# A change to a kernel

A Trainium2 kernel in raw Bass. Each change is traced through the code before it is run; then its result is given, and at the end why.

## The inputs

From the reference program:

~~~python
D_MODEL = 1024
BATCH = 1
SEQ = 256
DEPTH = 2
HEAD_DIM = 64
N_HEADS_A = 8
N_HEADS_B = 8
N_KV_B = 2
GQA_GROUP = N_HEADS_B // N_KV_B
DILATED_BRANCHES = ((128, 1), (512, 4), (2048, 16))
SWA_WINDOW = 128
BLK = 128
ROPE_THETA = 10000.0
D_FF = 3584
N_EXPERTS = 8
TOP_K = 2
RMS_EPS = 1e-5
WIDTH_A = N_HEADS_A * HEAD_DIM
WIDTH_B = N_HEADS_B * HEAD_DIM
KV_WIDTH_B = N_KV_B * HEAD_DIM
MIX_WIDTH = WIDTH_A + WIDTH_B
IN_SIZES = (WIDTH_A, WIDTH_A, WIDTH_A, WIDTH_B, KV_WIDTH_B, KV_WIDTH_B)
IN_WIDTH = sum(IN_SIZES)
IN_SPLITS = tuple(int(c) for c in np.cumsum(IN_SIZES)[:-1])
N_DENSE = (DEPTH + 1) // 2
N_MOE = DEPTH // 2
DEPTH_2 = 1
CTX_LEN = 256
GRID_W = 64
N_HEADS = 8
D_ATTN = N_HEADS * 2 * HEAD_DIM
D_HYENA = D_MODEL
SHORT_CONV = 3
FILTER_EMB = 33
FILTER_ORDER = 64
DECAY_TARGET = 1e-2
FAST_DECAY_PCT = 0.3
SLOW_DECAY_PCT = 1.5
D_FF_2 = 2816
Q_BLOCK = 128
N_MOD = 9
N_PROJ = 3 * D_HYENA + 3 * D_ATTN + 2 * D_MODEL
EPS = 1e-6
_drawn_inputs = setup_inputs
def setup_inputs(seed=0):
    out = dict(first_inputs(seed))
    for name, value in second_inputs(seed + 1).items():
        if name != "x":
            out[name + "_2"] = value
    return out
def setup_inputs(seed=0):
    import zlib
    import numpy as np
    out = dict(_drawn_inputs(seed))
    spreads = {}
    factors = {'mix_norm_a': 3.757,
     'mix_norm_b': 3.913,
     'sinks': 4.783,
     'ffn_norm': 3.191,
     'final_norm': 2.795,
     'b_ada_2': 3.733,
     'norm_g_2': 4.8,
     'hy_conv_b_2': 36.881,
     'filt_b1_2': 4.479,
     'filt_b2_2': 4.377,
     'filt_b3_2': 3.135,
     'filt_freq_2': 8.0,
     'lambda_k1_2': 24.632,
     'subln_g_2': 64.0,
     'lambda_q2_2': 3.835,
     'lambda_k2_2': 6.613}
    for name, (base, spread) in spreads.items():
        noise = np.random.default_rng([zlib.crc32(name.encode()), seed]).standard_normal(out[name].shape)
        drawn = base * np.exp(spread * noise) if base else spread * noise
        out[name] = jnp.asarray(drawn.astype(out[name].dtype))
    for name, factor in factors.items():
        out[name] = (out[name] * factor).astype(out[name].dtype)
    return out
~~~

## The kernel

This version passes the check below. Parts that the changes do not touch are left out, as marked.

~~~python
import math
from contextlib import ExitStack
import numpy as np
import concourse.bass as bass
from concourse import mybir
F32 = mybir.dt.float32
F32R = mybir.dt.float32r
I32 = mybir.dt.int32
U32 = mybir.dt.uint32
ALU = mybir.AluOpType
ACT = mybir.ActivationFunctionType
X = mybir.AxisListType.X
P = 128
SEQ = 256
D = 1024
KC = D // P
TILES = SEQ // P
# ... lines 18 to 21 left out
NE = 8
# ... lines 23 to 36 left out
def shape_constants():
# ... lines 38 to 59 left out
    first = {k: v for k, v in parts.items()}
    parts = {}
    half = HD // 2
# ... lines 63 to 71 left out
    tt = t[:, None]
# ... lines 73 to 100 left out
    def pack(ps):
        at, cols, off = {}, [], 0
# ... lines 103 to 109 left out
def build(nc, t, out, AT1, N1, AT2, N2):
    ctx = ExitStack()
    with ctx:
        def sb(name, shape, dt=F32):
            return ctx.enter_context(nc.sbuf_tensor(name, shape, dt))
        def sem(name):
            return ctx.enter_context(nc.semaphore(name))
# ... lines 117 to 126 left out
        xn = sb("xn", [P, TILES, D])
# ... lines 128 to 143 left out
        rout = sb("rout", [P, KC, NE])
        sg = sb("sg", [P, 2, FB])
        hh = sb("hh", [P, 2, FB])
        ss = sb("ss", [P, 4])
        std = sb("std", [P, 4])
        rr = sb("rr", [P, 4])
        posi = sb("posi", [P, TILES], I32)
        posf = sb("posf", [P, TILES])
        cosT = sb("cosT", [P, TILES, HD])
        sinT = sb("sinT", [P, TILES, HD])
        small = sb("small", [P, 512])
        idx8 = sb("idx8", [P, TILES, 8], U32)
# ... lines 156 to 161 stand in the diff
        with nc.sbuf_tensor("arenaR", [P, AR_N], F32R) as arenaR:
            pass
        with nc.sbuf_tensor("xs", [P, 2, KC, SEQ], F32R) as xs:
            pass
        SHARED = 2 * KC * P + TILES * P * 3 + TILES * NE
        sb("below", [P, SHARED])
        xgs = sb("xgs", [P, 2, KC, P], F32R)
        As = sb("As", [P, 2, 2, KC // 2, BW], F32R)
        Bs = sb("Bs", [P, FB // P, 2, D], F32R)
        hds = sb("hds", [P, 2, 2, FB // P, P], F32R)
        f32 = lambda v: v.bitcast(F32)
        def ar(off, *shape):
            n = int(np.prod(shape))
            assert off + n <= AR_N, (off, n)
            v = arena[:, off:off + n]
            if len(shape) == 1:
                return v
            if len(shape) == 2:
                return v.rearrange("p (a b) -> p a b", a=shape[0])
            return v.rearrange("p (a b c) -> p a b c", a=shape[0], b=shape[1])
        vec_row = arow[:, :, :].rearrange("p w n -> p (w n)")
        qkT = ar(0, 14, SEQ)
        S = [ar(3584, 4, 384), ar(5120, 4, 384)]
# ... lines 185 to 198 left out
        xgT = ar(0, KC, P)
        ye = arenaR[:, 1024:1024 + D], hTR[:, 0:4, :].rearrange("p k n -> p (k n)")
        sel = ar(2048, TILES, P)
# ... lines 202 to 207 stand in the diff
        H0 = 5120 + N2
        hs, hd, ha = ar(H0, TILES, D), ar(H0 + 2048, TILES, D), ar(H0 + 4096, TILES, D)
        flt = ar(H0 + 6144, 1024)
        decay = ar(H0 + 6144 + 1024, D)
        H0 -= D
        x0T, uT = ar(H0, KC, SEQ), ar(H0 + 2048, KC, SEQ)
        utok = ar(H0 + 4096, TILES, D)
        Y = ar(H0 + 6144, 4, D)
        assert H0 + 6144 + 4096 <= AR_N
        YH = ar(0, TILES, D)
        V2 = ar(2048, 4, D)
        qT2 = ar(6144 + 256, KC, SEQ)
# ... lines 220 to 243 left out
        ps = ctx.enter_context(nc.psum_tensor("ps", [P, 8, 512], F32))
        def k1(name):
            o, n = AT1[name]
            return c1[:, o:o + n]
# ... lines 248 to 250 left out
        ident = k1("ident")
        ones = k1("ones")
        ident_in, consts_in, vecs_in, ctx_in, rows_in, pos_in = (sem(n) for n in ("ident_in", "consts_in", "vecs_in", "ctx_in", "rows_in", "pos_in"))
        x_in = [sem(f"x_in{tt}") for tt in range(TILES)]
        c2_in, w4_in, filt_in, rope2_in = (sem(n) for n in ("c2_in", "w4_in", "filt_in", "rope2_in"))
        A_full = [[sem(f"A_full{s}{h}") for h in range(2)] for s in range(2)]
        B_full = [sem(f"B_full{s}") for s in range(2)]
        A_lo_free = sem("A_lo_free")
        tile_done = sem("tile_done")
        vt_done, vt_copied, c_silu = sem("vt_done"), sem("vt_copied"), sem("c_silu")
        row_copied, spread, spread_copied, gain_in, pool_step, mods_ready = (sem(n) for n in ("row_copied", "spread", "spread_copied", "gain_in", "pool_step", "mods_ready"))
        act_step, dve_step = sem("act_step"), sem("dve_step")
        ang_ready, table_ready = sem("ang_ready"), sem("table_ready")
        x_ready, x_tile, eps_ready = sem("x_ready"), sem("x_tile"), sem("eps_ready")
        pn_std, pn_xn, pn_tp, pn_hi, pn_lo = (sem(n) for n in ("pn_std", "pn_xn", "pn_tp", "pn_hi", "pn_lo"))
        nrm_std, nrm_xn, nt_tp, nt_act, nt_dve = (sem(n) for n in ("nrm_std", "nrm_xn", "nt_tp", "nt_act", "nt_dve"))
        pj_act, pj_dve = sem("pj_act"), sem("pj_dve")
        silu_done, h_ready, tp_done, hdT_ready, down_done, acc_free = (sem(n) for n in ("silu_done", "h_ready", "tp_done", "hdT_ready", "down_done", "acc_free"))
        A_high, A_split = sem("A_high"), sem("A_split")
        B_high, B_low = sem("B_high"), sem("B_low")
        hd_high = sem("hd_high")
        xs_high, xs_split, xr_high, xr_split, xg_high, xg_split = (sem(n) for n in ("xs_high", "xs_split", "xr_high", "xr_split", "xg_high", "xg_split"))
        gcol_ready = sem("gcol_ready")
        rope_ready, qt_tp, qt_act, qt_dve = (sem(n) for n in ("rope_ready", "qt_tp", "qt_act", "qt_dve"))
        sc_done, nm_ready, e_ready, p_ready = (sem(n) for n in ("sc_done", "nm_ready", "e_ready", "p_ready"))
# ... lines 276 to 281 stand in the diff
        z_used, ut_tp, ut_copied, u_mm, y_ready, i_mm, i_used = (sem(n) for n in ("z_used", "ut_tp", "ut_copied", "u_mm", "y_ready", "i_mm", "i_used"))
        lam_ready, sl_sq, sl_std = sem("lam_ready"), sem("sl_sq"), sem("sl_std")
        s2_mm, s2_max, s2_exp, s2_p, s2_tp, s2_pt, s2_pv, s2_o = (sem(n) for n in ("s2_mm", "s2_max", "s2_exp", "s2_p", "s2_tp", "s2_pt", "s2_pv", "s2_o"))
        gates_open = sem("gates_open")
        y_mixed = sem("y_mixed")
        y_high = sem("y_high")
        xh_high, xh_low, z_first, i_lin, u_high, u_split = (sem(n) for n in ("xh_high", "xh_low", "z_first", "i_lin", "u_high", "u_split"))
        o_scaled, ot_tp, ot_hi, ot_lo = (sem(n) for n in ("o_scaled", "ot_tp", "ot_hi", "ot_lo"))
        wo_std, x_mixed, pn_plain, fin_std, x_out = (sem(n) for n in ("wo_std", "x_mixed", "pn_plain", "fin_std", "x_out"))
        out_done = sem("out_done")
        a, b, s, f, ja, jd, q, xc = 0, 0, 0, 0, 0, 0, 0, 0
        ph = {}
        A_LANDED, TILES_THROUGH, landed, through = [], [], [[0, 0], [0, 0]], 0
# ... lines 295 to 303 left out
        def proj(name, nb, tiles=2, by="both", split=False):
# ... lines 305 to 310 left out
        def ffn(name, nb, times=1, loads=2):
# ... lines 312 to 355 left out
        PN, at = {}, dict(std=0, xn=0, tp=0, hi=0, lo=0)
# ... lines 357 to 376 left out
        def pairs(eng, nb, first=0, straight=False):
# ... lines 378 to 390 left out
        def blocks(eng, nb, body, head=1):
# ... lines 392 to 404 left out
        def ffn_count(p, T, e, i, u, tt, back=0):
            return e * (2 * p["nb"]) + i * 4 + (2 * u + (tt + 1) * (2 // T) - 2 * back + p["s"])
        def thru(p, T, e, i, u, tt, back=0):
# ... lines 408 to 420 left out
            def done(self, ins):
                ins.then_inc(self.sm, 1)
                self.n += 1
                self.eng.wait_ge(self.sm, self.n)
        block = ctx.enter_context(nc.Block())
        @block.sync
        def _(sp):
            w2d = lambda ap: ap.rearrange("(k p) n -> p k n", p=P)
            def half_free(a, h):
# ... lines 430 to 433 left out
                else:
                    sp.wait_ge(tile_done, TILES_THROUGH[a - 2])
            def load_A(a, n, w, width=BW, first=0):
                v = w2d(w)
                for h in range(2):
# ... lines 439 to 441 left out
                    sp.dma_start(ringA[:, a % 2, sl, 0:width], v[:, sl, bass.ds(n * BW + first, width)]).then_inc(A_full[a % 2][h], 16)
# ... lines 443 to 448 left out
            def load_ffn(p, wg, wu, wd, e=0, ring=None, also=None):
                nb = p["nb"]
                vd = wd.rearrange("(k p) n -> p k n", p=P)
                def A(n, i, u):
                    a0 = p["a"] + u
                    for h in range(2):
                        if isinstance(i, int) and i == 0 and a0 - 2 not in SPLIT:
                            half_free(a0, h)
                        else:
                            sp.wait_ge(A_split, e * (2 * nb) + i * 4 + (2 * (p["q"] + u) - 3 + h))
                        sl = slice(4 * h, 4 * h + 4)
                        sp.dma_start(ringA[:, a0 % 2, sl, 0:FB], w2d(wg)[:, sl, bass.ds(n * FB, FB)]).then_inc(A_full[a0 % 2][h], 16)
                        sp.dma_start(ringA[:, a0 % 2, sl, FB:BW], w2d(wu)[:, sl, bass.ds(n * FB, FB)]).then_inc(A_full[a0 % 2][h], 16)
                def B(n, i, u):
                    b0 = p["b"] + u
                    v = e * nb + i * 2 + (b0 - 1)
                    if started(v):
                        sp.wait_ge(B_low, v)
                    sp.dma_start(ringB[:, b0 % 2, :, :], vd[:, bass.ds(n * 2, 2), :]).then_inc(B_full[b0 % 2], 16)
# ... lines 468 to 478 left out
                with sp.Fori(2, nb // 2) as i:
# ... lines 480 to 482 left out
                    B(i * 2, i, 0)
                m = nb // 2
                if nb % 2:
                    A(nb - 1, m, 0)
                    B(nb - 2, m - 1, 1)
                    B(nb - 1, m, 0)
                else:
                    B(nb - 1, m - 1, 1)
            def load_experts(p, wg, wu, wd):
                nb = p["nb"]
# ... lines 493 to 499 stand in the diff
                        sl = slice(4 * h, 4 * h + 4)
                        sp.dma_start(ringA[:, a0 % 2, sl, :], w2d((wg, wu)[u](e))[:, sl, bass.ds(i * BW, BW)]).then_inc(A_full[a0 % 2][h], 16)
                def B(e, i, u):
                    n, b0 = i * 2 + u, p["b"] + u
                    v = e * nb + i * 2 + (b0 - 1)
# ... lines 505 to 523 stand in the diff
                    ("c_2", 8), ("c_ctx_2", 8), ("hy_bias_2", 8)]
            at = 0
            for tt in range(TILES):
                sp.dma_start(x[:, tt, :], t["x"][tt * P:(tt + 1) * P, :]).then_inc(x_in[tt], 16)
            sp.dma_start(c1[:, 0:P], t["const1"][:, 0:P]).then_inc(ident_in, 16)
            for n, r in rows:
                sp.dma_start(vst[at:at + r, 0, :], t[n].rearrange("(r q) -> r q", q=P)).then_inc(vecs_in, 16)
                at += r
# ... lines 532 to 571 left out
            sp.dma_start(xn[0:64, :, :].rearrange("p a b -> p (a b)"), t["filt_w4_2"]).then_inc(w4_in, 16)
# ... lines 573 to 593 left out
        def _(pe):
            mm = nc.tensor.matmul
            tr = nc.tensor.transpose
# ... lines 597 to 612 left out
            def turn_rows(nm, tt, hf):
                p = PN[nm]
                pe.wait_ge(pn_xn, p["xn"] + (2 * hf + tt if p["mixed"] else tt) + 1)
# ... lines 616 to 618 left out
            def rows_split(nm, tt, hf):
                pe.wait_ge(pn_lo, PN[nm]["lo"] + rows_at(nm, tt, hf) + 1)
            def project_split(p, nm, after):
                nb, T = p["nb"], p["tiles"]
# ... lines 623 to 625 left out
                for n in range(nb):
                    a0 = p["a"] + n
                    cols = FB if nb % 2 and n == nb - 1 else BW
                    for tt in range(T):
# ... lines 630 to 644 left out
                        m.then_inc(tile_done, 1)
            def project(p, lhs, bank=lambda u, tt: 4 + 2 * u + tt, last_cols=BW, between=None):
                nb, T = p["nb"], p["tiles"]
# ... lines 648 to 650 left out
                for n, i, u in pairs(pe, nb, straight=not p["ja"]):
                    a0 = p["a"] + u
                    cols = last_cols if nb % 2 and isinstance(n, int) and n == nb - 1 else BW
                    for tt in range(T):
# ... lines 655 to 662 left out
                        m.then_inc(tile_done, 1)
                    if between and n == 0:
                        between()
            def feed(p, lhs, T, e=0, ready=None, xsm=None, after=None, head=1, leads=True, drains=True, rows=None, turns_free=None):
                nb = p["nb"]
                def gu_rows():
                    for tt in range(T):
                        for h in range(2):
# ... lines 671 to 676 left out
                            if h == 1:
                                m.then_inc(tile_done, 1)
# ... lines 679 to 683 left out
                def gu(i, u, h):
                    a_ = e * (2 * nb) + i * 4 + (2 * (p["q"] + u) + h + 1)
                    for tt in range(T):
# ... lines 687 to 698 left out
                        if h == 1:
                            m.then_inc(tile_done, 2 // T)
# ... lines 701 to 711 left out
                def down(i, u, tts=range(T), weights=None):
                    first = isinstance(i, int) and i == 0 and u == 0
# ... lines 714 to 750 left out
            def gate_or_up(e, i, u, h, T, lhs, ready, rows_split_):
                for tt in range(T):
# ... lines 753 to 766 left out
                    if h == 1:
                        m.then_inc(tile_done, 2 // T)
# ... lines 769 to 780 left out
            def down_part(e, i, u, T, weights=None, qs=range(2)):
                first = isinstance(i, int) and i == 0 and u == 0
                for tt in range(T):
# ... lines 784 to 788 left out
                    for q in qs:
                        for n, (l, r) in enumerate(((0, 0), (0, 1), (1, 0))):
                            for half in range(2):
                                m = mm(ps[:, 4 + 2 * tt + half, :], hds[:, u if T == 1 else tt, l, q, :], (Bs[:, q, r, :] if weights is None else weights[r][:, q, :])[:, half * 512:(half + 1) * 512],
                                       start=first and q == 0 and n == 0, stop=q == 1 and n == 2, skip_group_check=True)
                    if 1 in qs:
                        m.then_inc(down_done, 2 // T)
            def all_tokens(e):
                def body(i, u, last):
                    for h in range(2):
                        gate_or_up(e, i, u, h, 2, split_stream, 1, xr_split)
                    if u:
                        for part in range(2):
# ... lines 802 to 816 stand in the diff
                    pe.wait_ge(acc_free, e + (moe["f"] + 1))
                    if not isinstance(e, int) or e < NE - 1:
                        pe.wait_ge(xg_ready, 2 * e + 4)
                final = isinstance(e, int) and e == NE - 1
                if final != bool(tt):
                    pe.wait_ge(added, 2 * e + tt)
                bank = 2 if final and tt else 6
# ... lines 824 to 827 left out
            def expert(e):
                first, final = isinstance(e, int) and e == 0, isinstance(e, int) and e == NE - 1
                def after(n):
                    if n in (2, 3) and not first:
                        scatter(e - 1, n - 2)
                    if n == NB1 - 2:
                        pe.wait_ge(selg_ready, e + 1)
                        for tt in range(TILES):
# ... lines 836 to 842 stand in the diff
                    if not lead:
                        turn_part(e, i - 1, u, 1)
                    gate_or_up(e, i, u, 1, 1, lambda l, tt, k: xgs[:, l, k, :], 2 * e + 1, xg_split)
                    if last and final:
# ... lines 847 to 858 left out
            def spread_row(n, bank=1):
# ... lines 860 to 868 left out
                else:
                    for q, (g, who) in enumerate(GATE_OF[m]):
                        pe.wait_ge(spread_copied, units_before(n) + q)
                        mm(ps[:, bank, :], k1("pick")[:, who * P:(who + 1) * P], arow[:, n % 2, :], start=True, stop=True).then_inc(spread, 1)
            def modulation(n, bank=1):
# ... lines 874 to 885 left out
                m.then_inc(tile_done, 1)
            def heads(l):
# ... lines 888 to 919 left out
                def values(g, js=range(4)):
                    gi = 4 * l + g
                    if gi:
                        pe.wait_ge(o_done, gi)
# ... lines 924 to 1001 left out
            def logits(tt):
                pe.wait_ge(pn_hi, PN["ffn1"]["hi"] + tt + 1)
                pe.wait_ge(pn_lo, PN["ffn1"]["lo"] + tt + 1)
# ... lines 1005 to 1015 left out
            before, c0 = k1("before"), 2 * NE
# ... lines 1017 to 1020 left out
                last = mm(ps[:, 0, c0 + 2 * NE:c0 + 3 * NE], ones, chosen[:, tt, :], start=tt == 0, stop=tt == TILES - 1)
            last.then_inc(slot_mm, 1)
            spread_row(16, 5)
# ... lines 1024 to 1030 stand in the diff
                expert(NE - 1)
                idle_products(2)
                for tt in range(TILES):
                    scatter(NE - 1, tt)
            with pe.Else():
                with pe.Fori(0, NE - 1) as e:
# ... lines 1037 to 1042 left out
            def x_rows_out(n):
                if n == 1:
                    pe.wait_ge(x_ready, XR["moe"])
                if n in (2, 3):
                    pe.wait_ge(pn_hi, PN["ff0x"]["hi"] + n - 1)
                    pe.wait_ge(pn_lo, PN["ff0x"]["lo"] + n - 1)
            feed(ph["ff0c"], lambda l, tt, k: split_c[l][:, k, tt * P:(tt + 1) * P], 2, ready=2 * ph["ff0c"]["xc"] + 1, xsm=xs_split, head=2, drains=False, after=x_rows, turns_free=x_rows_out)
            feed(ph["ff0x"], lambda l, tt, k: split_x[l][:, k, tt * P:(tt + 1) * P], 2, ready=2 * ph["ff0x"]["xc"] + 1, xsm=xs_split, leads=False)
            def context_tile(q):
# ... lines 1052 to 1061 left out
                m.then_inc(tile_done, 1)
# ... lines 1063 to 1129 left out
            for n in range(6):
                for h in range(2):
# ... lines 1132 to 1134 left out
                    for j in range(4):
# ... lines 1136 to 1142 left out
                        if h:
                            m.then_inc(tile_done, 1)
# ... lines 1145 to 1168 left out
            def project_late(p, first, lhs):
                for n in range(p["nb"]):
                    G = first + n
                    for h in range(2):
# ... lines 1173 to 1175 left out
                        for tt in range(TILES):
                            if h == 0 and G >= 4:
                                pe.wait_ge(*((pj_dve, ph["hyo"]["jd"] + G - 3) if tt else (pj_act, ph["hyo"]["ja"] + G - 3)))
                            m = products(p, n, h, ps[:, (2 * G + tt) % 8, :], tt, lhs)
                            if h:
                                m.then_inc(tile_done, 1)
# ... lines 1182 to 1209 left out
            def gates_part(n):
# ... lines 1211 to 1217 left out
                if half:
                    m.then_inc(tile_done, 1)
# ... lines 1220 to 1251 left out
            for n in range(2):
                for h in range(2):
                    weights_split(p, n, h)
                    for tt in range(TILES):
# ... lines 1256 to 1258 left out
                        if h:
                            m.then_inc(tile_done, 1)
# ... lines 1261 to 1266 left out
            for n, h, tt in ((0, 0, 0), (0, 0, 1), (0, 1, 0), (1, 0, 0), (1, 1, 0), (0, 1, 1), (1, 0, 1), (1, 1, 1)):
# ... lines 1268 to 1274 left out
                if h:
                    m.then_inc(tile_done, 1)
# ... lines 1277 to 1281 left out
            for hf in range(2):
                turn_rows("ff1", 0, hf)
            feed(ph["ff1"], split_stream, 2, rows="ff1")
        @block.gpsimd
# ... lines 1286 to 1291 stand in the diff
                last = G.tensor_tensor(modT[:, j, :, :], modT[:, j, :, :], vcol[:, 2, 8 * m:8 * m + 8].unsqueeze(2).broadcast_to([P, KC, 2]), ALU.add)
            ch.done(last)
            for j in range(3):
                for who in range(2):
                    ch.done(G.tensor_scalar(adaS[:, j, who, :], modT[:, 2 * j + 1, :, who], 1.0, None, ALU.add))
# ... lines 1297 to 1302 stand in the diff
                pool.dma_start(vec_row, t["b_ada_2"][bias * D:(bias + 1) * D].partition_broadcast(P)).then_inc(gain_in, 16)
                pool.wait_ge(gain_in, 32 * w + 16)
                for g in rows_:
                    ch.done(G.tensor_tensor(gateG[:, g, :], gateG[:, g, :], vec_row, ALU.add))
                pool.dma_start(vec_row, t["norm_g_2"][gain * D:(gain + 1) * D].partition_broadcast(P)).then_inc(gain_in, 16)
                for g in rows_:
                    ch.done(G.tensor_scalar(gateG[:, g, :], gateG[:, g, :], fac, None, ALU.mult))
                pool.wait_ge(gain_in, 32 * w + 32)
                for g in rows_:
                    ch.done(G.tensor_tensor(gateG[:, g, :], gateG[:, g, :], vec_row, ALU.mult))
                pool.sem_inc(mods_ready, 1)
        @block.scalar
        def _(act):
# ... lines 1316 to 1362 left out
            def late_high(p, n, h):
                a0 = p["a"] + n
                if not (p["name"] == "wo" and n == 1):
                    act.wait_ge(*((tile_done, TILES_THROUGH[a0 - 1]) if h else (A_lo_free, a0)))
# ... lines 1367 to 1372 left out
            def copy_out(p, dst, func=ACT.Copy, last_cols=BW, bank=lambda u, tt: 4 + 2 * u + tt, straight=True):
                nb, T = p["nb"], p["tiles"]
                for n, i, u in pairs(act, nb, straight=straight):
                    cols = last_cols if nb % 2 and isinstance(n, int) and n == nb - 1 else BW
                    for tt in range(0, T, 2 if p["by"] == "both" else 1):
                        act.wait_ge(tile_done, i * (2 * T) + (u * T + tt + 1 + p["td"]))
                        A(dst(tt, n, cols), ps[:, bank(u, tt), 0:cols], func).then_inc(pj_act, 1)
            def A_parts(p, e, i, u, h, fresh=False):
# ... lines 1381 to 1385 left out
                else:
                    act.wait_ge(tile_done, e * (2 * p["nb"]) + i * 4 + TILES_THROUGH[p["a"] + u - 1])
                A(As[:, h, 0, :, :], ringA[:, (p["a"] + u) % 2, 4 * h:4 * h + 4, :], ACT.Copy).then_inc(A_high, 1)
            def x_parts(src, c, high=xs_high):
# ... lines 1390 to 1392 left out
                else:
                    act.wait_ge(pn_hi, PN["ffn1"]["hi"] + 2)
                for h in range(2):
                    A(xs[:, 0, 4 * h:4 * h + 4, :], src[:, 4 * h:4 * h + 4, :], ACT.Copy).then_inc(high, 1)
            def feed(p, T, e=0, ahead=False, head=1, leads=True, drains=True, before=None, within=None, split_rows=None):
# ... lines 1398 to 1405 left out
                def body(i, u, last):
# ... lines 1407 to 1421 left out
                    for tt in range(T):
                        act.wait_ge(tile_done, thru(p, T, e, i, u, tt))
# ... lines 1424 to 1448 left out
            def modulation(n, bank=1):
                act.wait_ge(tile_done, ADA[n][1])
# ... lines 1451 to 1453 left out
            def unit_high(e, i, u, h):
# ... lines 1455 to 1458 left out
                else:
                    act.wait_ge(tile_done, e * (2 * NB1) + i * 4 + TILES_THROUGH[p["a"] + u - 1])
# ... lines 1461 to 1469 left out
            def gate_silu(e, i, T):
                p = ph["moe"]
                for tt in range(T):
                    act.wait_ge(tile_done, thru(p, T, e, i, 0, tt))
# ... lines 1474 to 1509 left out
            def expert(e):
                first, final = isinstance(e, int) and e == 0, isinstance(e, int) and e == NE - 1
                def before(n):
                    if n == 0 and final:
                        act.wait_ge(gathered, 2 * NE)
# ... lines 1515 to 1561 left out
            for l in range(2):
# ... lines 1563 to 1566 left out
                else:
                    act.wait_ge(tile_done, p["td"])
# ... lines 1569 to 1588 left out
                for n in range(5):
                    cols = FB if n == 4 else BW
                    act.wait_ge(tile_done, p["td"] + 2 * n + 1)
# ... lines 1592 to 1691 left out
            with act.If(act.value_load(most[0:1, 0:1], min_val=0, max_val=SEQ) < CAP + 1):
# ... lines 1693 to 1695 left out
                with act.Fori(1, NE - 1) as e:
                    expert(e)
                expert(NE - 1)
            with act.Else():
                act.wait_ge(pn_lo, PN["ffn1"]["lo"] + 2)
                x_parts(hT, None, xr_high)
                with act.Fori(0, NE - 1) as e:
                    all_tokens(e)
                all_tokens(NE - 1)
                for h in range(2):
                    context_high(h)
            def acc_squares(nm, *turned):
                act.wait_ge(*turned)
                act.wait_ge(down_done, ph[nm]["s"] + 2 * NB2)
                squares(lambda tt: ps[:, 4 + 2 * tt:6 + 2 * tt, :].rearrange("p a b -> p (a b)"), 1, 1e-6)
            def x_rows(n):
# ... lines 1712 to 1714 left out
                if n in (2, 3):
                    tt = n - 2
                    scale, shift = mod_cols(0, 0)
                    act.wait_ge(pn_tp, PN["ff0x"]["tp"] + 2 * tt + 1)
# ... lines 1719 to 1721 left out
                if n == 3:
                    act.wait_ge(pn_hi, PN["ff0x"]["hi"] + 2)
                    act.wait_ge(pn_lo, PN["ff0x"]["lo"] + 2)
# ... lines 1725 to 1742 left out
            def context_out(q):
                n, tt = q // 2, q % 2
                act.wait_ge(tile_done, ph["kvc"]["td"] + q + 1)
# ... lines 1746 to 1783 left out
            for n in range(6):
# ... lines 1785 to 1788 left out
                for c in range(4 * n, 4 * n + 4):
                    act.wait_ge(tile_done, ph["z"]["td"] + c + 1)
# ... lines 1791 to 1806 left out
            for nm, n in LATE[6:14]:
# ... lines 1808 to 1810 left out
                act.wait_ge(tile_done, p["td"] + 2 * n + 1)
# ... lines 1812 to 1832 left out
            for n in range(16):
# ... lines 1834 to 1843 left out
                if n % 2:
                    tile, p = n // 2, ph["gt2"]
                    act.wait_ge(tile_done, p["td"] + tile + 1)
# ... lines 1847 to 1852 left out
            def out_high(at, hf, **kw):
                for tt in range(TILES):
                    act.wait_ge(ot_tp, at + 2 * hf + tt + 1)
# ... lines 1856 to 1872 left out
            def mixed_first(tt):
                act.wait_ge(tile_done, p["td"] + 2 * tt + 1)
                ch.done(A(fnrow[:, 0:BW], ps[:, 4 + tt, :], ACT.Square, accum_out=ss[:, tt:tt + 1]))
                ch.done(A(std[:, 2 + tt:3 + tt], ss[:, tt:tt + 1], ACT.Identity, scale=1.0 / D, bias=epsc[1e-6]))
            def mixed_root(tt):
                act.wait_ge(tile_done, p["td"] + 2 * tt + 2)
# ... lines 1879 to 1881 left out
            def split_rows(tt):
                sl = slice(tt * P, (tt + 1) * P)
                act.wait_ge(pn_tp, PN["ff1"]["tp"] + 2 * tt + 2)
# ... lines 1885 to 1910 left out
        def _(dve):
# ... lines 1912 to 1940 left out
            def tile_scale(nm, tt, src, nth, sl=slice(0, D), j=None):
# ... lines 1942 to 1945 left out
                V.tensor_scalar(tokens(nm)[:, tt, sl], src[:, tt, sl], rr[:, j:j + 1], None, ALU.mult).then_inc(pn_xn, 1)
# ... lines 1947 to 1967 left out
            def copy_out(p, dst, last_cols=BW, bank=lambda u, tt: 4 + 2 * u + tt):
                nb, T = p["nb"], p["tiles"]
                for n, i, u in pairs(dve, nb, straight=True):
                    cols = last_cols if nb % 2 and n == nb - 1 else BW
                    for tt in range(1, T, 2):
                        dve.wait_ge(tile_done, n * T + tt + 1 + p["td"])
                        V.tensor_copy(dst(tt, n, cols), ps[:, bank(u, tt), 0:cols]).then_inc(pj_dve, 1)
            def add_out(p, n, tt):
                dve.wait_ge(tile_done, 2 * n + tt + 1 + p["td"])
# ... lines 1977 to 2042 left out
            def gate_times_up(e, i, T):
                p = ph["moe"]
                for tt in range(T):
                    dve.wait_ge(silu_done, ffn_count(p, T, e, i, 1, tt))
                    dve.wait_ge(tile_done, thru(p, T, e, i, 1, tt))
# ... lines 2048 to 2059 left out
            def one_hot(e, n, gated):
                flat = lambda v: v[:, bass.ds(e, 1), :].rearrange("p o t -> p (o t)")
                pcol, gcol = (small[:, 346:348], small[:, 348:350]) if gated else (small[:, 350:352], small[:, 352:354])
                V.tensor_copy(pcol, flat(slots))
                V.tensor_copy(gcol, flat(gates)).then_inc(col_ready, 1)
                dve.wait_ge(col_ready, n)
                for tt in range(TILES):
                    if gated:
                        last = V.tensor_scalar(selg[:, tt, :], k1("iota"), pcol[:, tt:tt + 1], gcol[:, tt:tt + 1], ALU.is_equal, ALU.mult)
# ... lines 2069 to 2074 stand in the diff
                    g = vcol[:, 0, 24 + 4 * half:28 + 4 * half].unsqueeze(2).broadcast_to([P, 4, P])
                    V.tensor_tensor(xgT[:, 4 * half:4 * half + 4, :], ps[:, 6 + half, :].rearrange("p (k s) -> p k s", k=4), g, ALU.mult).then_inc(xg_ready, 1)
            def add(e, tt):
                dve.wait_ge(mixed_back, 2 * e + (tt + 1))
                b = 2 if tt and isinstance(e, int) and e == NE - 1 else 6
                V.tensor_tensor(x[:, tt, :], x[:, tt, :], ps[:, b:b + 2, :].rearrange("p a b -> p (a b)"), ALU.add).then_inc(added, 1)
                dve.wait_ge(added, 2 * e + (tt + 1))
# ... lines 2082 to 2084 left out
            def expert(e):
                first, final = isinstance(e, int) and e == 0, isinstance(e, int) and e == NE - 1
                def after(n):
                    if n in (0, 1) and final:
# ... lines 2089 to 2101 stand in the diff
                    lead = first and isinstance(i, int) and i == 0
                    nxt = (i + 1, 0) if u else (i, 1)
                    if isinstance(i, int) and i == 1 and u == 0 and not first:
                        y_low(e - 1)
# ... lines 2106 to 2109 left out
                    if isinstance(i, int) and i == 2 and u == 0 and not first:
                        add(e - 1, 1)
                    if last and final:
# ... lines 2113 to 2148 left out
            def post(name, src, g, stream, signal):
# ... lines 2150 to 2159 left out
                V.tensor_tensor(stream[:, :, :], stream[:, :, :], xn[:, :, :], ALU.add).then_inc(x_ready, 1)
# ... lines 2161 to 2199 left out
            for l in range(2):
# ... lines 2201 to 2228 left out
                for n in range(5):
                    cols = FB if n == 4 else BW
                    dve.wait_ge(tile_done, p["td"] + 2 * n + 2)
# ... lines 2232 to 2252 left out
                kind = lambda g: "dil" if g < 2 else "win"
# ... lines 2254 to 2275 left out
                def outputs(g):
# ... lines 2277 to 2281 left out
                    last.then_inc(o_done, 1)
# ... lines 2283 to 2352 left out
            ixf = small[:, 288:304].rearrange("p (t e) -> p t e", t=TILES)
# ... lines 2354 to 2365 left out
                V.tensor_scalar(small[:, 320:328], k1("iota")[:, 0:NE], ixf[:, tt, 0:1], small[:, 310 + tt:311 + tt], ALU.is_equal, ALU.mult)
                ch.done(V.tensor_scalar(small[:, 328:336], k1("iota")[:, 0:NE], ixf[:, tt, 1:2], small[:, 312 + tt:313 + tt], ALU.is_equal, ALU.mult))
                ch.done(V.tensor_tensor(gates[:, :, tt], small[:, 320:328], small[:, 328:336], ALU.add))
                ch.done(V.tensor_scalar(chosen[:, tt, :], k1("iota")[:, 0:NE], ixf[:, tt, 0:1], None, ALU.is_equal))
                ch.done(V.scalar_tensor_tensor(chosen[:, tt, :], k1("iota")[:, 0:NE], ixf[:, tt, 1:2], chosen[:, tt, :], ALU.is_equal, ALU.add))
# ... lines 2371 to 2376 left out
            V.tensor_reduce(small[:, 344:345], ps[:, 0, c0 + 2 * NE:c0 + 3 * NE], X, ALU.max).then_inc(most_ready, 1)
# ... lines 2378 to 2382 left out
            with dve.If(dve.value_load(most[0:1, 0:1], min_val=0, max_val=SEQ) < CAP + 1):
                one_hot(0, 1, False)
# ... lines 2385 to 2390 left out
                with dve.Fori(1, NE - 1) as e:
                    expert(e)
                expert(NE - 1)
                for tt in range(TILES):
# ... lines 2395 to 2400 stand in the diff
                        if u:
                            gate_times_up(e, i, 2)
                        for h in range(2):
                            unit_low(e, *nxt, h)
# ... lines 2405 to 2413 left out
                    V.tensor_copy(gcol, gates[:, bass.ds(e, 1), :].rearrange("p o t -> p (o t)")).then_inc(gcol_ready, 1)
# ... lines 2415 to 2428 left out
            def x_rows(n):
                if n == 0:
                    dve.wait_ge(nrm_std, SQ["final"])
# ... lines 2432 to 2435 left out
                if n in (1, 2):
                    tt, m = n - 1, mod_cols(0, 0)
                    dve.wait_ge(pn_tp, PN["ff0x"]["tp"] + 2 * tt + 2)
# ... lines 2439 to 2445 left out
            def x_scale(n):
                if n == 1:
                    dve.wait_ge(x_ready, XR["final"])
# ... lines 2449 to 2551 left out
            for nm, n in LATE[6:14]:
# ... lines 2553 to 2555 left out
                dve.wait_ge(tile_done, p["td"] + 2 * n + 2)
# ... lines 2557 to 2610 left out
            for tt in range(TILES):
                o8 = O2[:, tt, :].rearrange("p (h d) -> p h d", d=P)
                V.tensor_tensor(o8, o8, small[:, 416 + 8 * tt:424 + 8 * tt].unsqueeze(2).broadcast_to([P, 8, P]), ALU.mult).then_inc(o_scaled, 1)
            def out_low(at, hf, gain=None):
                for tt in range(TILES):
                    dve.wait_ge(ot_hi, at + 2 * hf + tt + 1)
# ... lines 2617 to 2622 left out
            def mix(n, tt):
                p, c = ph["dao"], slice(n * BW, (n + 1) * BW)
                dve.wait_ge(tile_done, p["td"] + 2 * n + tt + 1)
# ... lines 2626 to 2655 left out
            def mixed_add(tt):
                V.tensor_tensor(x[:, tt, :], x[:, tt, :], xn[:, tt, :], ALU.add).then_inc(x_mixed, 1)
# ... lines 2658 to 2709 left out
~~~

## The check

Each version is built for the chip and then run in the instruction-level simulator with its race detector on. The run must end, and the outputs must be finite and agree with the reference within bounds. A version can fail by a data race, a semaphore race, a deadlock, NaN or inf, wrong values, a read of memory that it has not written, or a refusal by the build. The simulator fills memory that was never written with NaN and refuses most reads of bytes that still belong to an earlier tile.

## Change 1, to the kernel above

~~~diff
--- before.py
+++ after.py
@@ -156,6 +156,8 @@
         gates = sb("gates", [P, NE, TILES])
         slots = sb("slots", [P, NE, TILES])
         most = sb("most", [P, 1], I32)
+        place = sb("place", [P, 2 * TILES], U32)
+        taken = nc.dram_tensor("taken", ((NE + 1) * P, D), F32, kind="Internal").ap()
         AR_N = 18688
         with nc.sbuf_tensor("arena", [P, AR_N], F32) as arena:
             pass
@@ -202,6 +204,8 @@
         selg = ar(2304, TILES, P)
         selT = arenaR[:, 2560:2560 + TILES * P].rearrange("p (t s) -> p t s", t=TILES)
         chosen = ar(2816, TILES, NE)
+        xrow = ar(3072, D)
+        blank = ar(18192, 256)
         sgW, hhW = (hT[:, k:k + 4, :].rearrange("p k n -> p (k n)").rearrange("p (t n) -> p t n", t=TILES) for k in (0, 4))
         KF = ar(0, 5, D)
         c2 = ar(5120, N2)
@@ -276,6 +280,7 @@
         pt_done, pt_act, pt_dve, pv_done, o_done = (sem(n) for n in ("pt_done", "pt_act", "pt_dve", "pv_done", "o_done"))
         rt_done, rt_ready, rt_exp = sem("rt_done"), sem("rt_ready"), sem("rt_exp")
         slot_mm, most_ready, col_ready, sel_ready, selg_ready = (sem(n) for n in ("slot_mm", "most_ready", "col_ready", "sel_ready", "selg_ready"))
+        cleared, placed, put, rows_back = (sem(n) for n in ("cleared", "placed", "put", "rows_back"))
         gathered, xg_ready, selg_tp, selgT_ready, mixed_back, added = (sem(n) for n in ("gathered", "xg_ready", "selg_tp", "selgT_ready", "mixed_back", "added"))
         f_mm, f_arg, f_sin, f_dec, f_h = (sem(n) for n in ("f_mm", "f_arg", "f_sin", "f_dec", "f_h"))
         k_mm, k_copied, rn_mm = sem("k_mm"), sem("k_copied"), sem("rn_mm")
@@ -493,7 +498,7 @@
                 def A(e, i, u):
                     a0 = p["a"] + u
                     for h in range(2):
-                        if isinstance(e, int) and isinstance(i, int) and i == 0:
+                        if isinstance(e, int) and e == 0 and isinstance(i, int) and i == 0:
                             half_free(a0, h)
                         else:
                             sp.wait_ge(A_split, e * (2 * nb) + i * 4 + (2 * (p["q"] + u) - 3 + h))
@@ -505,19 +510,32 @@
                     if started(v):
                         sp.wait_ge(B_low, v)
                     sp.dma_start(ringB[:, b0 % 2, :, :], wd(e).rearrange("(k p) n -> p k n", p=P)[:, bass.ds(n * 2, 2), :]).then_inc(B_full[b0 % 2], 16)
-                def rest(e):
-                    with sp.Fori(1, nb // 2) as i:
+                def pairs_of(e, first, last):
+                    with sp.Fori(first, last) as i:
                         for u in range(2):
                             A(e, i, u)
                             B(e, i - 1, u)
+                def rows_of_next(e):
+                    sp.wait_ge(tile_done, e * (2 * nb) + (p["td"] + 2))
+                    sp.dma_start(xrow, taken[bass.ds(e * P + P, P), :]).then_inc(rows_back, 16)
+                def rest(e):
+                    pairs_of(e, 1, 4)
+                    if isinstance(e, int) and e == 0:
+                        sp.wait_ge(put, 16 * 2 * TILES)
+                    rows_of_next(e)
+                    pairs_of(e, 4, nb // 2)
+                def start(e):
+                    for u in range(2):
+                        A(e, 0, u)
+                        B(e - 1, nb // 2 - 1, u)
                 for u in range(2):
                     A(0, 0, u)
                 rest(0)
-                with sp.Fori(1, NE) as e:
-                    for u in range(2):
-                        A(e, 0, u)
-                        B(e - 1, nb // 2 - 1, u)
+                with sp.Fori(1, NE - 1) as e:
+                    start(e)
                     rest(e)
+                start(NE - 1)
+                pairs_of(NE - 1, 1, nb // 2)
                 B(NE - 1, nb // 2 - 1, 0)
                 return lambda: B(NE - 1, nb // 2 - 1, 1)
             rows = [("attn_norm", 16), ("ffn_norm", 16), ("mix_norm_a", 8), ("mix_norm_b", 8), ("norm_g_2", 48),
@@ -802,15 +820,22 @@
                             turn_part(e, i, part, 2)
                             down_part(e, i, part, 2)
                 blocks(pe, NB1, body)
-            def gather(e):
-                pe.wait_ge(sel_ready, e + 1)
-                if not isinstance(e, int) or e >= 2:
-                    pe.wait_ge(added, 2 * e - 2)
+            def gather_first():
+                pe.wait_ge(sel_ready, 1)
                 for half in range(2):
                     for k in range(4):
                         for tt in range(TILES):
                             o = (4 * half + k) * P
                             last = mm(ps[:, 6 + half, k * P:(k + 1) * P], xn[:, tt, o:o + P], sel[:, tt, :], start=tt == 0, stop=tt == TILES - 1)
+                    last.then_inc(gathered, 1)
+            def turn_taken(e):
+                pe.wait_ge(rows_back, 16 * e)
+                if not isinstance(e, int) or e >= 2:
+                    pe.wait_ge(added, 2 * e - 2)
+                for half in range(2):
+                    for k in range(4):
+                        o = (4 * half + k) * P
+                        last = tr(ps[:, 6 + half, k * P:(k + 1) * P], xrow[:, o:o + P], ident)
                     last.then_inc(gathered, 1)
             def scatter(e, tt):
                 if tt == 0:
@@ -836,7 +861,7 @@
                             last = tr(ps[:, 3, tt * P:(tt + 1) * P], selg[:, tt, :], ident)
                         last.then_inc(selg_tp, 1)
                         if not final:
-                            gather(e + 1)
+                            turn_taken(e + 1)
                 def body(i, u, last):
                     lead = first and isinstance(i, int) and i == 0
                     gate_or_up(e, i, u, 0, 1, lambda l, tt, k: xgs[:, l, k, :], 2 * e + 1, xg_split)
@@ -1024,7 +1049,7 @@
             spread_row(17, 4)
             pe.wait_ge(most_ready, 2)
             with pe.If(pe.value_load(most[0:1, 0:1], min_val=0, max_val=SEQ) < CAP + 1):
-                gather(0)
+                gather_first()
                 expert(0)
                 with pe.Fori(1, NE - 1) as e:
                     expert(e)
@@ -1286,6 +1311,10 @@
         def _(pool):
             G = nc.gpsimd
             ch = Chain(pool, pool_step)
+            ch.done(G.memset(blank, 0.0))
+            pool.wait_ge(o_done, 4)
+            for g in range(NE + 1):
+                pool.dma_start(taken[g * P:(g + 1) * P, :].rearrange("p (a b) -> p a b", a=4), blank.unsqueeze(1).broadcast_to([P, 4, 256])).then_inc(cleared, 16)
             pool.wait_ge(vt_copied, 1)
             pool.wait_ge(spread_copied, units_before(16))
             for m, j in COL_OF.items():
@@ -1297,6 +1326,11 @@
                     last = G.tensor_tensor(adaS[:, j, who, :], adaS[:, j, who, :], vcol[:, 0, 48 + 16 * j:56 + 16 * j], ALU.mult)
                 ch.done(last)
             pool.sem_inc(mods_ready, 1)
+            pool.wait_ge(cleared, 16 * (NE + 1))
+            pool.wait_ge(pn_xn, PN["ffn1"]["xn"] + 2)
+            pool.wait_ge(placed, 1)
+            for j in range(2 * TILES):
+                pool.indirect_dma_start(out=taken[:, :], out_offset=bass.IndirectOffsetOnAxis(ap=place[:, j:j + 1], axis=0), in_=xn[:, j % 2, :], in_offset=None).then_inc(put, 16)
             pool.wait_ge(spread_copied, units_before(NADA))
             pool.wait_ge(pn_lo, PN["ff0x"]["lo"] + 2)
             for w, (gain, bias, rows_, fac) in enumerate(((1, 2, (0, 1), 0.5), (3, 5, (2,), 1.0), (5, 8, (3,), 0.5))):
@@ -2069,6 +2103,16 @@
                     else:
                         last = V.tensor_scalar(sel[:, tt, :], k1("iota"), pcol[:, tt:tt + 1], None, ALU.is_equal)
                 last.then_inc(selg_ready if gated else sel_ready, 1)
+            def places():
+                at, hit, to = small[:, 400:416].rearrange("p (t e) -> p t e", t=TILES), small[:, 416:448].rearrange("p (j e) -> p j e", j=2 * TILES), small[:, 448:452]
+                for tt in range(TILES):
+                    last = V.scalar_tensor_tensor(at[:, tt, :], k1("iota")[:, 0:NE], float(P), slots[:, :, tt], ALU.mult, ALU.add)
+                ch.done(last)
+                for j in range(2 * TILES):
+                    last = V.scalar_tensor_tensor(hit[:, j, :], k1("iota")[:, 0:NE], ixf[:, j % 2, j // 2:j // 2 + 1], at[:, j % 2, :], ALU.is_equal, ALU.mult)
+                ch.done(last)
+                ch.done(V.tensor_reduce(to, hit, X, ALU.add))
+                V.tensor_copy(place[:, :], to).then_inc(placed, 1)
             def dispatch(e):
                 for half in range(2):
                     dve.wait_ge(gathered, 2 * e + (half + 1))
@@ -2089,13 +2133,12 @@
                         context_low(n)
                     if n == 2 and not first:
                         add(e - 1, 0)
+                    if n == 3 and first:
+                        places()
                     if n == 4:
                         if not first:
                             dve.wait_ge(selg_tp, e)
-                        one_hot(e, 2 * e + 2, True)
-                    if n == 5 and not final:
-                        dve.wait_ge(gathered, 2 * e + 2)
-                        one_hot(e + 1, 2 * e + 3, False)
+                        one_hot(e, e + 2, True)
                     if n == NB1 - 2 and not final:
                         dispatch(e + 1)
                 def body(i, u, last):
@@ -2395,6 +2438,7 @@
                     add(NE - 1, tt)
                 dve.wait_ge(added, TILES * NE)
             with dve.Else():
+                places()
                 def all_tokens(e):
                     def body(i, u, last):
                         nxt = (i + 1, 0) if u else (i, 1)
~~~

### Trace

1. Hunks in order.
 - Adds `place` (SBUF U32 [P,4]) and `taken` (DRAM, 9*128 rows by 1024).
 - Adds the arena views `xrow` (3072, 1024 columns) and `blank` (18192, 256 columns).
 - Adds semaphores `cleared`, `placed`, `put`, `rows_back`.
 - `load_experts`: the condition on `half_free`, the loop over pairs split at 4, a load of `taken` into `xrow`, and the last expert peeled.
 - PE: `gather` becomes `gather_first`, and `turn_taken` transposes `xrow` into banks 6 and 7.
 - Pool: memset of `blank`, nine clearing DMAs, four indirect scatters of `xn`.
 - DVE: `places()`, new `col_ready` counts, and the removal of `one_hot(e + 1, ..., False)`. `places()` is also called in the Else branch.

2. Row indices. `at = iota * 128 + slot`, then `hit` keeps the chosen expert and a reduce leaves one number. With at most 128 tokens per expert, the rows are e*128+slot with slot 0..127, so the four scatters name distinct rows up to 1023. In the overflow branch a slot can reach 255, giving 7*128+255 = 1151, and `taken` has 1152 rows. Bounds hold. The rows not named come from the zero fill, and `pool.wait_ge(cleared, 16 * (NE + 1))` waits for all 144 before the first scatter. Each index, at most 1151, is exact in fp32.

3. `col_ready`. `one_hot(0, 1, False)` gives 1. Expert 0 waits 2, expert 3 waits 5, expert 7 waits 9, each after its own increment. The removed `one_hot` took a `gathered` wait with it, but `dispatch(e + 1)` still waits `gathered` 2(e+1)+1 and +2. The counts close.

4. Does the new `put` wait stall the loader for ever? For expert 0, `pairs_of(0, 1, 4)` first issues A units 2..7 and B units 0..5. DVE reaches `places()` at n == 3, which needs only early units. Pool then issues four scatters, 64 in all, against `sp.wait_ge(put, 16 * 2 * TILES)` = 64. No cycle shows in the printed lines.

5. Loader condition. `A(7, 0, u)` was never called with an integer e = 7 before; it now is, through `start(NE - 1)`. The added `e == 0` sends it to the `A_split` wait, the same formula as experts 1..6. B for expert 6's last pair is issued there, and `pairs_of(7, 1, 7)` issues B up to pair 5 of expert 7, followed by the two B calls for pair 6. Nothing is missed or loaded twice.

6. Is `xrow` safe against its own reader? `rows_of_next(e)` waits `tile_done` at e*28 + td + 2 (14 units of 2 each), which is the completion of unit 0 of expert e. `turn_taken(e)` was issued on PE before that unit, so the old row block has been consumed. For e = 0 the new data waits for `put`. `turn_taken(e + 1)` waits `rows_back` 16*(e+1), and only one such load is in flight at a time. This half is ordered.

7. Who else owns columns 3072..4095? The arena, `arenaR` and `xs` are allocated and released one after another, so they share a base. On that base follow, with no lines left out between:
 - `below`: SHARED = 2*8*128 + 2*128*3 + 2*8 = 2048 + 768 + 16 = 2832 columns, which is 11328 bytes and a multiple of 32.
 - `xgs = sb("xgs", [P, 2, KC, P], F32R)`: 2048 columns, 2832..4879. The high part is 2832..3855, the low part 3856..4879.
 - `As`: 2*2*4*512 = 8192, to 13071.
 - `Bs`: 2*2*1024 = 4096, to 17167.
 - `hds`: 2*2*2*128 = 1024, to 18191.

 The new `blank` at 18192 starts exactly after `hds`, which confirms the sum. `xrow` at 3072..4095 lies wholly inside `xgs`: the high part from column 240 of its 1024, and the first 240 columns of the low part.

8. Is `xgs` dead when the load lands? The body of `expert(e)` on PE calls `gate_or_up(e, i, u, 0, 1, lambda l, tt, k: xgs[:, l, k, :], ...)` and again with h = 1 for every i and u. All 14 units of expert e take their token operand from `xgs`. The load is issued after `pairs_of(e, 1, 4)`, with a wait for unit 0 only; the `A_split` waits for units 6 and 7 track the splitting of earlier weights. Nothing waits for unit 13. For e = 0 the DMA is queued once A units 2..7 are issued and `put` reaches 64, while units up to 13 remain to be multiplied. For e = 3 the threshold is 84 + td + 2, again with most of the units ahead. `pairs_of(e, 4, 7)` comes after the `xrow` load on the same queue, so units 8..13 have not even been loaded when it is issued. Their matmuls must run afterwards and read `xgs` for the same expert.

9. Could a weight semaphore order it by accident? The later A loads use `A_full`, a different semaphore from `rows_back`, and they are queued behind the `xrow` load, so they do not hold its write back. PE waits `rows_back` only in `turn_taken(e + 1)`, after unit 12. Hence the DMA write of columns 3072..4095 and the matmul reads of `xgs` in units around 5 to 7 have no order between them. Even when the write lands early, units 8..13 multiply unsplit raw rows of the next expert as if they were the high and low parts, so the values are wrong too.

10. Remaining places. `place` is written by DVE and read by Pool after `placed`. The transpose from `xrow` is fp32 with an fp32 `ident` into PSUM, 512 columns per bank, which is one bank. `blank` is read by the clearing DMAs, and `cleared` is waited in full. The users of the arena tail in attention and the reuse of `xn` depend on lines left out; the printed lines do not decide them.

11. Weighing. The counters and the row table close. The overlap of `xrow` with `xgs` is present on every schedule of the expert branch: a DMA write against TensorE reads with no wait between. Wrong numbers would follow from the same overlap, but the race detector meets the unordered pair first. The forecast is a data race in SBUF.

Verdict before the run: it fails with a data race (chance of passing: 4 in 100).

### Result

The version failed with a data race.

~~~text
RaceCondition: Single-core race (core 0)
WRITE(arena) without proper synchronization with prior op READ(xgs) which is PE instruction #2605, but this WRITE is only synchronized with PE instructions through #2564. The current op is SDMA packets on HWDGE queue of SP (qSPDynamicHW) engines 0,1,2,3,4,5,6,7,8,9,10,11,12,13,14,15 (#176 on engine 0).
Prior Instruction I-3673 :  PE Matmult out=[dt.float32@ps_set:[[4096, 128], [1, 512]]] in=[dt.float32r@As_set:[[8192, 128], [1, 512]], dt.float32r@xgs_set+1024:[[2048, 128], [1, 128]]] start_tensor_calc=False stop_tensor_calc=False tile_size=(128, 128) tile_position=(0, 0) 
Current Instruction I-366 :  SP DMACopy wait:S[tile_done]>=76 out=[dt.float32@arena_set+3072:[[18688, 128], [1, 1024]]] in=[dt.float32@taken_set+131072:[[1024, 128], [1, 1024]]] queue=qSPDynamicHW mode=Copy oob_is_err=True cce_op=AluOpType.bypass single_packet=False ant_dge_precooked=True  update:S[rows_back]+=16
~~~

## Trying a fix

Steps 7 to 9 found it: the `taken` load into `arena` column 3072 waits `tile_done` 76, unit 0 of expert 0, while PE matmult #2605 still reads `xgs`, beyond #2564. `xrow` needs columns already dead then: `xgT`, 0 to 1023.

~~~diff
--- before.py
+++ after.py
@@ -205,5 +205,5 @@
         selT = arenaR[:, 2560:2560 + TILES * P].rearrange("p (t s) -> p t s", t=TILES)
         chosen = ar(2816, TILES, NE)
-        xrow = ar(3072, D)
+        xrow = ar(0, D)
         blank = ar(18192, 256)
         sgW, hhW = (hT[:, k:k + 4, :].rearrange("p k n -> p (k n)").rearrange("p (t n) -> p t n", t=TILES) for k in (0, 4))
@@ -2134,6 +2134,4 @@
                     if n == 2 and not first:
                         add(e - 1, 0)
-                    if n == 3 and first:
-                        places()
                     if n == 4:
                         if not first:
@@ -2424,4 +2422,5 @@
             p = ph["moe"]
             gcol = small[:, 340:342]
+            places()
             with dve.If(dve.value_load(most[0:1, 0:1], min_val=0, max_val=SEQ) < CAP + 1):
                 one_hot(0, 1, False)
@@ -2439,5 +2438,4 @@
                 dve.wait_ge(added, TILES * NE)
             with dve.Else():
-                places()
                 def all_tokens(e):
                     def body(i, u, last):
~~~

Unit 0 likely follows both splits of `xgT`, so the load meets no reader; `dispatch` overwrites each half only after `gathered` for that half's transposes. `places()` now runs once before the branch: traced in both arms, its three `ch.done` calls would advance `n` by six against three increments, a likely deadlock afterwards. Left-out users of `small` 400 to 451 and of `blank`'s columns are the remaining risk. Chance of passing: 77 in 100.

The patched version passed the check.

The run confirms that `xrow` at columns 0 to 1023 clears the race in the expert branch; the patched version was not run on a chip. It cures that fault without a new wait, and `places()` loses its overlap with expert 0. The `places()` hunks were not tested alone. Still to mend is the Else branch: `x_parts` fills `xs`, columns 0 to 4095, and the loader's row loads likely run there too.

## Why change 1 failed

A DMA into shared arena bytes must wait for their last reader; `rows_of_next(e)` waits for the first unit's. The original kernel had no `xrow` load, so no DMA of this kind wrote over `xgs` during an expert's units. The code leaves a chip open to wrong values: units 8 to 13 get their weights requested only after this load, and nothing holds its write back until they have read `xgs`. The Trainium skill's architecture page calls unsynchronised access to one memory a real hazard.

The trace in hindsight. Steps 7 and 8 decided it: the column sum and the wait for unit 0 only.

Step 11, "The counters and the row table close", is false, and step 4, "No cycle shows in the printed lines", looks at the expert branch alone. `places()` is traced in both branches and calls `ch.done` three times in each. `done` raises `self.n` in Python, while only one branch runs. With n steps before, the Else copy's first wait asks for n + 4 when n + 1 have happened, a hang there (not run). The patched version calls `places()` once, before the branch, so it lacks this fault.

Step 10 left the arena tail to left-out lines. The patched version keeps `blank` at 18192 and passes, so the run met no fault there in the branch it took.

To carry over. When a new buffer is a view into an arena whose base is shared with later allocations, add up the columns of those tensors, for each branch of a runtime If, and check that the write waits for the last reader, not the first. Where a helper that counts in Python is called in both branches, recount its waits for each branch.
